# Feed-forward down projection over five PSUM banks, with a chunk-major last block that overlaps the output transposes and stores

A Trainium2 kernel in raw Bass, reviewed for correctness before it was run.

## The reference

~~~python
import jax, jax.numpy as jnp
from jax import lax
import numpy as np
D_MODEL = 1024
BATCH = 1
SEQ = 1024
DEPTH = 1
DEC_BATCH = 8
DEC_SEQ = 1
PAST_LEN = 1024
PAGE_SIZE = 128
MIX_W = D_MODEL
LRU_W = MIX_W // 2
LRU_BLOCKS = 8
LRU_BW = LRU_W // LRU_BLOCKS
CONV_W = 4
LRU_C = 8.0
N_HEADS = 8
HEAD_DIM = (MIX_W - LRU_W) // N_HEADS
ATT_W = N_HEADS * HEAD_DIM
N_KV_HEADS = 2
KV_GROUP = N_HEADS // N_KV_HEADS
ROT_DIM = HEAD_DIM // 4
ROPE_THETA = 500000.0
IDX_HEADS = 4
IDX_DIM = 64
TOPK_MAX = 256
Q_BLOCK = 128
D_FF = -(-8 * D_MODEL // (3 * 256)) * 256
EPS = 1e-6
IN_SIZES = (LRU_W, LRU_W, ATT_W, N_KV_HEADS * HEAD_DIM, N_KV_HEADS * HEAD_DIM,
            IDX_HEADS * IDX_DIM, IDX_DIM, IDX_HEADS)
IN_W = sum(IN_SIZES)
kernel_name = 'hymba_rglru_dsa_decode_step'
def _split_points():
    pts, acc = [], 0
    for s in IN_SIZES[:-1]:
        acc += s
        pts.append(acc)
    return pts
def rms_norm(x, g):
    xf = x.astype(jnp.float32)
    y = xf * lax.rsqrt(jnp.mean(xf * xf, axis=-1, keepdims=True) + EPS)
    return (y * g.astype(jnp.float32)).astype(x.dtype)
def modulate(h, shift, scale):
    return h * (1.0 + scale[:, None, :]) + shift[:, None, :]
def rope_partial(x, pos):
    half = ROT_DIM // 2
    freq = ROPE_THETA ** (-jnp.arange(half, dtype=jnp.float32) / half)
    ang = pos.astype(jnp.float32)[:, None] * freq
    ang = ang.reshape(ang.shape[:1] + (1,) * (x.ndim - 3) + (half,))
    cos, sin = jnp.cos(ang), jnp.sin(ang)
    xr = x[..., :ROT_DIM].astype(jnp.float32)
    x1, x2 = xr[..., :half], xr[..., half:]
    rot = jnp.concatenate([x1 * cos - x2 * sin, x2 * cos + x1 * sin], axis=-1).astype(x.dtype)
    return jnp.concatenate([rot, x[..., ROT_DIM:]], axis=-1)
def causal_conv(x, buf, w, b):
    t = x.shape[1]
    xp = jnp.concatenate([buf.astype(x.dtype), x], axis=1)
    y = b
    for i in range(CONV_W):
        y = y + xp[:, i:i + t] * w[i]
    return y, xp[:, xp.shape[1] - (CONV_W - 1):]
def rg_lru(x, h0, w_ra, b_ra, w_ix, b_ix, lam):
    bsz, t, c = x.shape
    xb = x.reshape(bsz, t, LRU_BLOCKS, LRU_BW)
    r = jax.nn.sigmoid(jnp.einsum('btni,nij->btnj', xb, w_ra).reshape(bsz, t, c) + b_ra)
    gi = jax.nn.sigmoid(jnp.einsum('btni,nij->btnj', xb, w_ix).reshape(bsz, t, c) + b_ix)
    log_a = -LRU_C * jax.nn.softplus(-lam.astype(jnp.float32)) * r.astype(jnp.float32)
    a = jnp.exp(log_a)
    inp = jnp.sqrt(-jnp.expm1(2.0 * log_a)) * gi.astype(jnp.float32) * x.astype(jnp.float32)
    def combine(left, right):
        a_l, b_l = left
        a_r, b_r = right
        return a_l * a_r, a_r * b_l + b_r
    a_cum, b_cum = lax.associative_scan(combine, (a, inp), axis=1)
    h = a_cum * h0.astype(jnp.float32)[:, None, :] + b_cum
    return h.astype(x.dtype), h[:, -1].astype(h0.dtype)
def sparse_attend(q, iq, iw, q_pos, k_all, v_all, ik_all, k_pos, topk):
    bsz, tq = q.shape[:2]
    s = jnp.einsum('bthd,bsd->bths', iq.astype(jnp.float32), ik_all.astype(jnp.float32)) * IDX_DIM ** -0.5
    score = jnp.einsum('bth,bths->bts', iw.astype(jnp.float32), jax.nn.relu(s)) * IDX_HEADS ** -0.5
    causal = k_pos[None, :] <= q_pos[:, None]
    score = jnp.where(causal[None], score, -jnp.inf)
    _, idx = lax.top_k(score, topk)
    valid = jnp.take(k_pos, idx) <= q_pos[None, :, None]
    bi = jnp.arange(bsz)[:, None, None]
    kg = k_all[bi, idx]
    vg = v_all[bi, idx]
    qg = q.reshape(bsz, tq, N_KV_HEADS, KV_GROUP, HEAD_DIM)
    logits = jnp.einsum('btngd,btsnd->btngs', qg.astype(jnp.float32), kg.astype(jnp.float32)) * HEAD_DIM ** -0.5
    logits = jnp.where(valid[:, :, None, None, :], logits, -jnp.inf)
    p = jax.nn.softmax(logits, axis=-1)
    o = jnp.einsum('btngs,btsnd->btngd', p.astype(vg.dtype), vg)
    return o.reshape(bsz, tq, ATT_W)
def hybrid_layer(x, c, pos, conv_buf, h0, past, lw):
    bsz, t = x.shape[:2]
    mod = jax.nn.silu(c) @ lw['ada_w'] + lw['ada_b']
    sh1, sc1, g1, sh2, sc2, g2 = jnp.split(mod, 6, axis=-1)
    h = modulate(rms_norm(x, lw['ln1_g']), sh1, sc1)
    xr, gr, q, k, v, iq, ik, iw = jnp.split(h @ lw['w_in'], _split_points(), axis=-1)
    xc, conv_new = causal_conv(xr, conv_buf, lw['conv_w'], lw['conv_b'])
    hr, h_last = rg_lru(xc, h0, lw['lru_wa'], lw['lru_ba'], lw['lru_wx'], lw['lru_bx'], lw['lru_lambda'])
    out_a = jax.nn.gelu(gr) * hr
    q = rope_partial(rms_norm(q.reshape(bsz, t, N_HEADS, HEAD_DIM), lw['q_norm_g']), pos)
    k = rope_partial(rms_norm(k.reshape(bsz, t, N_KV_HEADS, HEAD_DIM), lw['k_norm_g']), pos)
    v = v.reshape(bsz, t, N_KV_HEADS, HEAD_DIM)
    iq = rope_partial(iq.reshape(bsz, t, IDX_HEADS, IDX_DIM), pos)
    ik = rope_partial(ik, pos)
    if past is None:
        topk = min(TOPK_MAX, t // 4)
        nblk = t // Q_BLOCK
        def to_blocks(a):
            return jnp.moveaxis(a.reshape((bsz, nblk, Q_BLOCK) + a.shape[2:]), 1, 0)
        def one_block(args):
            qb, iqb, iwb, pb = args
            return sparse_attend(qb, iqb, iwb, pb, k, v, ik, pos, topk)
        ob = lax.map(one_block, (to_blocks(q), to_blocks(iq), to_blocks(iw), pos.reshape(nblk, Q_BLOCK)))
        out_b = jnp.moveaxis(ob, 0, 1).reshape(bsz, t, ATT_W)
    else:
        k_past, v_past, ik_past = past
        n_keys = k_past.shape[1] + t
        topk = min(TOPK_MAX, n_keys // 4)
        k_all = jnp.concatenate([k_past.astype(k.dtype), k], axis=1)
        v_all = jnp.concatenate([v_past.astype(v.dtype), v], axis=1)
        ik_all = jnp.concatenate([ik_past.astype(ik.dtype), ik], axis=1)
        k_pos = jnp.arange(n_keys, dtype=jnp.int32)
        out_b = sparse_attend(q, iq, iw, pos, k_all, v_all, ik_all, k_pos, topk)
    mix = jnp.concatenate([rms_norm(out_a, lw['gn_lru_g']), rms_norm(out_b, lw['gn_att_g'])], axis=-1) @ lw['w_out']
    x = x + g1[:, None, :] * mix
    h2 = modulate(rms_norm(x, lw['ln2_g']), sh2, sc2)
    ff = (jax.nn.silu(h2 @ lw['w_gate']) * (h2 @ lw['w_up'])) @ lw['w_down']
    x = x + g2[:, None, :] * ff
    return x, (k, v, ik, h_last, conv_new)
def setup_inputs(seed: int = 0) -> dict:
    key = jax.random.key(seed)
    ks = jax.random.split(key, 40)
    f32 = jnp.float32
    def nrm(k, shape, scale):
        return jax.random.normal(k, shape, f32) * scale
    def gain(k, shape):
        return 1.0 + 0.01 * jax.random.normal(k, shape, f32)
    n_pages = PAST_LEN // PAGE_SIZE
    n_used = DEC_BATCH * n_pages
    n_pool = n_used + (n_used + 3) // 4
    page_table = jax.random.permutation(ks[0], n_pool)[:n_used].reshape(DEC_BATCH, n_pages).astype(jnp.int32)
    u = jax.random.uniform(ks[1], (DEPTH, LRU_W), f32, 0.9, 0.999)
    base = u ** (1.0 / LRU_C)
    lru_lambda = jnp.log(base) - jnp.log1p(-base)
    return {
        'x_prompt': nrm(ks[2], (BATCH, SEQ, D_MODEL), 1.0),
        'x_sample': nrm(ks[3], (DEC_BATCH, DEC_SEQ, D_MODEL), 1.0),
        'cache_k': nrm(ks[4], (DEPTH, n_pool, PAGE_SIZE, N_KV_HEADS, HEAD_DIM), 1.0),
        'cache_v': nrm(ks[5], (DEPTH, n_pool, PAGE_SIZE, N_KV_HEADS, HEAD_DIM), 1.0),
        'cache_ik': nrm(ks[6], (DEPTH, n_pool, PAGE_SIZE, IDX_DIM), 1.0),
        'state_h': nrm(ks[7], (DEPTH, DEC_BATCH, LRU_W), 0.5),
        'state_conv': nrm(ks[8], (DEPTH, DEC_BATCH, CONV_W - 1, LRU_W), 1.0),
        'page_table': page_table,
        'c_prompt': nrm(ks[9], (BATCH, D_MODEL), 1.0),
        'c_sample': nrm(ks[10], (DEC_BATCH, D_MODEL), 1.0),
        'ada_w': nrm(ks[11], (DEPTH, D_MODEL, 6 * D_MODEL), 0.5 * D_MODEL ** -0.5),
        'ada_b': nrm(ks[12], (DEPTH, 6 * D_MODEL), 0.01),
        'ln1_g': gain(ks[13], (DEPTH, D_MODEL)),
        'w_in': nrm(ks[14], (DEPTH, D_MODEL, IN_W), D_MODEL ** -0.5),
        'conv_w': nrm(ks[15], (DEPTH, CONV_W, LRU_W), CONV_W ** -0.5),
        'conv_b': nrm(ks[16], (DEPTH, LRU_W), 0.01),
        'lru_wa': nrm(ks[17], (DEPTH, LRU_BLOCKS, LRU_BW, LRU_BW), LRU_BW ** -0.5),
        'lru_ba': nrm(ks[18], (DEPTH, LRU_W), 0.01),
        'lru_wx': nrm(ks[19], (DEPTH, LRU_BLOCKS, LRU_BW, LRU_BW), LRU_BW ** -0.5),
        'lru_bx': nrm(ks[20], (DEPTH, LRU_W), 0.01),
        'lru_lambda': lru_lambda,
        'q_norm_g': gain(ks[21], (DEPTH, HEAD_DIM)),
        'k_norm_g': gain(ks[22], (DEPTH, HEAD_DIM)),
        'gn_lru_g': gain(ks[23], (DEPTH, LRU_W)),
        'gn_att_g': gain(ks[24], (DEPTH, ATT_W)),
        'w_out': nrm(ks[25], (DEPTH, MIX_W, D_MODEL), MIX_W ** -0.5),
        'ln2_g': gain(ks[26], (DEPTH, D_MODEL)),
        'w_gate': nrm(ks[27], (DEPTH, D_MODEL, D_FF), D_MODEL ** -0.5),
        'w_up': nrm(ks[28], (DEPTH, D_MODEL, D_FF), D_MODEL ** -0.5),
        'w_down': nrm(ks[29], (DEPTH, D_FF, D_MODEL), D_FF ** -0.5),
    }
def reference(x_prompt, x_sample, cache_k, cache_v, cache_ik, state_h, state_conv, page_table,
              c_prompt, c_sample, ada_w, ada_b, ln1_g, w_in, conv_w, conv_b, lru_wa, lru_ba,
              lru_wx, lru_bx, lru_lambda, q_norm_g, k_norm_g, gn_lru_g, gn_att_g, w_out, ln2_g,
              w_gate, w_up, w_down):
    bsz, t = x_prompt.shape[:2]
    dbsz, dt = x_sample.shape[:2]
    n_pages = page_table.shape[1]
    past_len = n_pages * PAGE_SIZE
    pos_p = jnp.arange(t, dtype=jnp.int32)
    pos_s = past_len + jnp.arange(dt, dtype=jnp.int32)
    yp, ys = x_prompt, x_sample
    st_p, st_s = [], []
    for l in range(DEPTH):
        lw = {'ada_w': ada_w[l], 'ada_b': ada_b[l], 'ln1_g': ln1_g[l], 'w_in': w_in[l],
              'conv_w': conv_w[l], 'conv_b': conv_b[l], 'lru_wa': lru_wa[l], 'lru_ba': lru_ba[l],
              'lru_wx': lru_wx[l], 'lru_bx': lru_bx[l], 'lru_lambda': lru_lambda[l],
              'q_norm_g': q_norm_g[l], 'k_norm_g': k_norm_g[l], 'gn_lru_g': gn_lru_g[l],
              'gn_att_g': gn_att_g[l], 'w_out': w_out[l], 'ln2_g': ln2_g[l],
              'w_gate': w_gate[l], 'w_up': w_up[l], 'w_down': w_down[l]}
        zero_buf = jnp.zeros((bsz, CONV_W - 1, LRU_W), x_prompt.dtype)
        zero_h = jnp.zeros((bsz, LRU_W), state_h.dtype)
        yp, sp = hybrid_layer(yp, c_prompt, pos_p, zero_buf, zero_h, None, lw)
        past = (cache_k[l][page_table].reshape(dbsz, past_len, N_KV_HEADS, HEAD_DIM),
                cache_v[l][page_table].reshape(dbsz, past_len, N_KV_HEADS, HEAD_DIM),
                cache_ik[l][page_table].reshape(dbsz, past_len, IDX_DIM))
        ys, ss = hybrid_layer(ys, c_sample, pos_s, state_conv[l], state_h[l], past, lw)
        st_p.append(sp)
        st_s.append(ss)
    k_prompt = jnp.stack([s[0] for s in st_p])
    v_prompt = jnp.stack([s[1] for s in st_p])
    ik_prompt = jnp.stack([s[2] for s in st_p])
    h_prompt = jnp.stack([s[3] for s in st_p])
    conv_prompt = jnp.stack([s[4] for s in st_p])
    k_sample = jnp.stack([s[0] for s in st_s])
    v_sample = jnp.stack([s[1] for s in st_s])
    ik_sample = jnp.stack([s[2] for s in st_s])
    h_sample = jnp.stack([s[3] for s in st_s])
    conv_sample = jnp.stack([s[4] for s in st_s])
    return (yp, ys, k_prompt, v_prompt, ik_prompt, h_prompt, conv_prompt,
            k_sample, v_sample, ik_sample, h_sample, conv_sample)
_drawn_inputs = setup_inputs
def setup_inputs(seed=0):
    import zlib
    import numpy as np
    out = dict(_drawn_inputs(seed))
    spreads = {}
    factors = {'lru_ba': 28.348,
     'lru_bx': 8.0,
     'q_norm_g': 8.0,
     'k_norm_g': 7.06,
     'gn_lru_g': 45.143,
     'gn_att_g': 47.725,
     'ln2_g': 31.167}
    for name, (base, spread) in spreads.items():
        noise = np.random.default_rng([zlib.crc32(name.encode()), seed]).standard_normal(out[name].shape)
        drawn = base * np.exp(spread * noise) if base else spread * noise
        out[name] = __import__('jax').numpy.asarray(drawn.astype(out[name].dtype))
    for name, factor in factors.items():
        out[name] = (out[name] * factor).astype(out[name].dtype)
    return out
~~~

## The kernel before

This version passed the check below.

Parts that the change does not touch are left out, as marked.

~~~python
from contextlib import ExitStack
import numpy as np
import concourse.bass as bass
from concourse import mybir
P = 128
ALU = mybir.AluOpType
ACT = mybir.ActivationFunctionType
AX = mybir.AxisListType
F32 = mybir.dt.float32
F32R = mybir.dt.float32r
BF16 = mybir.dt.bfloat16
I32 = mybir.dt.int32
D = 1024
KD = D // P
T = 1024
NB = 8
NTOK = T + NB
NCH = 3
CW = NTOK // NCH
TAIL = CW - NB
NTT = T // P
ALLT = NTT + 1
LRU = 512
LT = LRU // P
NH, NKV, HD = 8, 2, 64
GRP = NH // NKV
IH = 4
TOPK = 256
QK = NH * HD + NKV * HD
IQK = IH * HD + HD + IH
HALF = 8
PG = 8
NPOOL = 80
NKEY = PG * P + 1
DFF = 2816
FT = DFF // P
EPS = 1e-6
C_LRU = 8.0
SCALE = HD ** -0.5
NEG = -1.0e30
FIRST_SEL = TOPK // P
C_ID, C_CAUS, C_ONE, C_E4, C_E4T, C_M4, C_E8, C_E8T, C_ROPE = 0, 128, 256, 384, 416, 424, 428, 492, 500
C_SEL = C_ROPE + ALLT * 2 * HALF
C_ALL = C_SEL + 9
V_LN1, V_LN2, V_CW, V_CB, V_BA, V_BX, V_LAM, V_GL, V_GA, V_ADA = 0, 8, 16, 32, 36, 40, 44, 48, 52, 56
V_ALL = 104
CHUNKS = [(1792, IQK), (1024, 384), (1408, 384)]
NU_LRU, NU_OUT = 8, 8
U_OUT = NU_LRU
U_FFN = NU_LRU + NU_OUT
FB = FT // 2
UPB = 6
SLOTS = 3
U_ALL = U_FFN + FB * UPB
S_OFF = {}
_o = 0
for _i in range(FIRST_SEL, NTT):
    S_OFF[_i] = _o
    _o += P * (_i + 1)
S_DEC = _o
S_ALL = _o + NKEY
SEL = [(i, P, P * (i + 1), S_OFF[i]) for i in range(FIRST_SEL, NTT)] + [(NTT, NB, NKEY, S_DEC)]
NSEL = len(SEL)
SEL_ACT = 4
KEY_BITS = 32
ADA = 12
ADA_1 = 4
NG = NTT * NKV
def tile_of(n):
    return n // NKV
def first_item(n):
    return 1 + key_count(n) + min(n + 1, NG - 1)
def q_item(n):
    return 0 if n == 0 else first_item(n - 1) - 1
def key_count(n):
    return sum(tile_of(q) + 1 for q in range(n))
def halves(w):
    return [(a, min(512, w - a)) for a in range(0, w, 512)]
def build(nc, a, o):
    ctx = ExitStack()
    with ctx:
        def sb(name, shape, dt=F32):
            return ctx.enter_context(nc.sbuf_tensor(name, shape, dt))
        def sem(name):
            return ctx.enter_context(nc.semaphore(name))
        consts = sb("consts", [P, C_ALL])
        ident = consts[:, C_ID:C_ID + P]
        caus = consts[:, C_CAUS:C_CAUS + P]
        ones = consts[:, C_ONE:C_ONE + P]
        vec = sb("vec", [P, V_ALL])
        stT = sb("stT", [P, P])
        gqk = sb("gqk", [P, 2, HD])
        cT = sb("cT", [P, KD, 32])
        mod = sb("mod", [P, 48, 1 + NB])
        g1p = sb("g1p", [P, KD, 1 + NB])
        wbd = sb("wbd", [P, 2, LT, P])
# ... lines 97 to 119 left out
        RH, RP = base, base + 2 * KD * NTOK * 4
        size = 2 * KD * NTOK * 4 + 133504
        ctx.enter_context(nc.sbuf_tensor("arena", [P, size // 4], F32))
        def at(name, shape, off, dt=F32):
            return nc.alloc_sbuf_tensor_at(name, shape, dt, offset=off)
        A_X = RP + 100480
# ... lines 126 to 147 left out
        RING = RP + 60352
# ... lines 149 to 183 left out
        lrow = at("lrow", [80, P], RP + 132544)
        attT = at("attT", [P, ALLT, LT, P], RP)
        kpg = [at(f"kpg{i}", [P, PG, P], RING + 4096 * i) for i in range(NB)]
        vpg = [at(f"vpg{i}", [P, PG, P], Q5 + 8192 + 4096 * i if i < 2 else RH + 34816 + 4096 * (i - 2))
               for i in range(NB)]
        kbT = [at(f"kbT{i}", [P, NKEY], RH + 16384 + 4160 * i) for i in range(2)]
        qb = at("qb", [P, NB, 72], RH + 24704)
        knew = at("knew", [P, NB], RH + 27008)
        dlg = at("dlg", [64, NKEY], RH + 27072)
        dpT = at("dpT", [P, PG, 64], RH + 31232)
        ddg = at("ddg", [64, 64], RH + 33280)
        ptl = at("ptl", [NB, 64], RH + 33536)
        nsq = [at(f"nsq{i}", [P, NTOK], RP + 39328 + 4160 * i) for i in range(2)]
        nr = [at(f"nr{i}", [P, NTOK], RP + 47648 + 4160 * i) for i in range(2)]
        nt = [at("nt", [P, NTOK], RP + 55968), nsq[0]]
        mixH = at("mixH", [P, KD, NTOK], RH, F32R)
        mixL = at("mixL", [P, KD, NTOK], RH + KD * NTOK * 4, F32R)
        h2H = at("h2H", [P, KD, NTOK], RH, F32R)
        h2L = at("h2L", [P, KD, NTOK], RH + KD * NTOK * 4, F32R)
        aH = at("aH", [P, 4, NTOK], RP, F32R)
        aL = at("aL", [P, 4, NTOK], RP + 16512, F32R)
        sg = at("sg", [P, NTOK], RP + 33024)
        af = at("af", [P, NTOK], RP + 47648)
        yo = [at(f"yo{i}", [P, D], RP + 39328 + 4096 * i) for i in range(2)]
        ps = ctx.enter_context(nc.psum_tensor("ps", [P, 8, 512], F32))
        spill = nc.dram_tensor("x_feature_major", (P, KD, NTOK), F32).ap()
        def wide(b):
            return ps[:, b:b + 3, 0:CW]
        def cols(ap):
            return ap.rearrange("p (c n) -> p c n", c=NCH)
        s_const = sem("const_loaded")
        s_small = sem("small_loaded")
        s_wbd0 = sem("gate_weights_cleared")
        s_wbd = sem("gate_weights_loaded")
        s_x = [sem(f"x_loaded{i}") for i in range(NTT)]
        s_ada = [sem(f"ada_loaded{i}") for i in range(3)]
        s_adb = [sem(f"ada_late_loaded{i}") for i in range(2)]
        s_adp = sem("ada_product")
        s_row = sem("ada_row_evacuated")
        s_modk = sem("ada_columns")
        s_csi = sem("c_silu_done")
        s_tr = sem("x_transposed")
# ... lines 226 to 318 left out
        s_xback = sem("x_reloaded")
        s_res = sem("residual_added")
        s_sq2 = sem("squares2_ready")
        s_su2 = sem("squares2_used")
        s_v2 = sem("variance2_ready")
        s_r2 = sem("root2_ready")
        s_t2 = sem("norm2_ready")
        s_h2 = sem("high2_ready")
        s_l2 = sem("low2_ready")
        s_sg = sem("gate_silu")
        s_af = sem("ffn_product")
        s_aH = sem("ffn_high")
        s_aL = sem("ffn_low")
        s_dn = sem("down_product")
        s_dne = sem("down_added")
        s_yt = sem("y_transposed")
        s_yea = sem("y_evacuated")
        s_y = sem("y_final")
        s_yst = [sem(f"y_stored{i}") for i in range(2)]
        s_out = sem("outputs_stored")
        w_in = a["w_in"][0]
        gate_src = a["w_gate"][0].rearrange("(k p) n -> p k n", p=P)
        up_src = a["w_up"][0].rearrange("(k p) n -> p k n", p=P)
        out_src = a["w_out"][0].rearrange("(k p) n -> p k n", p=P)
        in_src = w_in.rearrange("(k p) n -> p k n", p=P)
        ada_src = a["ada_w"][0].rearrange("(k p) n -> p k n", p=P)
        block = ctx.enter_context(nc.Block())
        @block.sync
        def _(sp):
            sp.dma_start(consts[:], a["consts"]).then_inc(s_const, 16)
            sp.dma_start(c_in[0:1, :], a["c_prompt"]).then_inc(s_small, 16)
            sp.dma_start(c_in[1:1 + NB, :], a["c_sample"]).then_inc(s_small, 16)
            sp.dma_start(xs_in[:], a["x_sample"].rearrange("b t d -> (b t) d")).then_inc(s_small, 16)
            for name, row, n in (("ln1_g", V_LN1, 8), ("ln2_g", V_LN2, 8), ("conv_b", V_CB, 4), ("lru_ba", V_BA, 4),
                                 ("lru_bx", V_BX, 4), ("lru_lambda", V_LAM, 4), ("gn_lru_g", V_GL, 4),
                                 ("gn_att_g", V_GA, 4), ("ada_b", V_ADA, 48)):
                sp.dma_start(vrows[row:row + n, :], a[name][0].rearrange("(r f) -> r f", f=P)).then_inc(s_small, 16)
# ... lines 356 to 377 left out
            sp.wait_ge(s_l, KD + 1)
            sp.dma_start(spill, xT[:]).then_inc(s_spill, 16)
            sp.wait_ge(s_cL, 1)
            load_chunk(2)
# ... lines 382 to 408 left out
            sp.dma_start(o["conv_sample"][0, :, 0:2, :], a["state_conv"][0, :, 1:3, :]).then_inc(s_out, 16)
            def load_unit(u, src, first=False):
                if u >= SLOTS:
                    sp.wait_ge(s_wL, u - SLOTS + 1)
                sp.dma_start(wraw[u % SLOTS][:], src).then_inc(s_wr[u % SLOTS], 16)
            sp.wait_ge(s_dsc, 1)
            sp.wait_ge(s_qkr, 1)
# ... lines 416 to 419 left out
            for j in range(ADA_1, ADA):
                if j >= ADA_1 + 2:
                    sp.wait_ge(s_adp, j - 1)
                sp.dma_start(adb[j % 2][:], ada_src[:, :, j * 512:(j + 1) * 512]).then_inc(s_adb[j % 2], 16)
            def pages(dst, name, ready, b):
                for g in range(PG):
                    page = sp.value_load(pt_sb[0:1, b * PG + g:b * PG + g + 1], min_val=0, max_val=NPOOL - 1)
# ... lines 427 to 449 left out
            sp.wait_ge(s_hd, NG)
            sp.dma_start(xT[:, 0:3, :], spill[:, 0:3, :]).then_inc(s_xback, 16)
            sp.wait_ge(s_xback, 16)
            sp.wait_ge(s_gL, LT)
            sp.dma_start(xT[:, 3:KD, :], spill[:, 3:KD, :]).then_inc(s_xback, 16)
            for n in range(3, NU_OUT):
                load_unit(U_OUT + n, out_src[:, :, n * P:(n + 1) * P])
            def load_ffn(u, slot, k, f0, n=0):
                sp.wait_ge(s_wL, n + (u - SLOTS + 1))
                if k < 4:
                    src = (gate_src, up_src)[k % 2][:, :, bass.ds(f0 * P + (k // 2) * P, P)]
                    sp.dma_start(wraw[slot][:], src).then_inc(s_wr[slot], 16)
                else:
                    src = a["w_down"][0][bass.ds(f0 * P + (k - 4) * P, P), :]
                    sp.dma_start(wraw[slot][:].rearrange("p k n -> p (k n)"), src).then_inc(s_wr[slot], 16)
            for k in range(4):
                load_ffn(U_FFN + k, (U_FFN + k) % SLOTS, k, 0)
            with sp.Fori(0, FB // 2) as i:
                for b in range(2):
                    for k in range(UPB):
                        u = U_FFN + 4 + UPB * b + k
                        load_ffn(u, u % SLOTS, k, i * 4 + (2 + 2 * b if k < 4 else 2 * b), i * (2 * UPB))
            for k in range(4, 6):
                u = U_ALL - 6 + k
                load_ffn(u, u % SLOTS, k, FT - 2)
            for i in range(ALLT):
                sp.wait_ge(s_yea, 2 * i + 2)
                if i < NTT:
                    sp.dma_start(o["y_prompt"][0, i * P:(i + 1) * P, :], yo[i % 2][:]).then_inc(s_yst[i % 2], 16)
                else:
                    sp.dma_start(o["y_sample"].rearrange("b t d -> (b t) d"),
                                 yo[i % 2][0:NB, :]).then_inc(s_yst[i % 2], 16)
            sp.wait_ge(s_yst[0], 16 * 5)
            sp.wait_ge(s_yst[1], 16 * 4)
            sp.wait_ge(s_ikst, 16 * 2)
            sp.wait_ge(s_kvst, 16 * 4)
            sp.wait_ge(s_out, 16 * 5)
        @block.gpsimd
        def _(pool):
            pool.memset(wbd[:], 0.0).then_inc(s_wbd0, 1)
            pool.wait_ge(s_wbd0, 1)
            for gate, name in enumerate(("lru_wa", "lru_wx")):
                for h in range(2):
                    pool.dma_start(wbd[h * 64:(h + 1) * 64, gate, :, h * 64:(h + 1) * 64],
                                   a[name][0].rearrange("(c h) i j -> h i c j", h=2)[h]).then_inc(s_wbd, 16)
            for j, (c0, w) in enumerate(CHUNKS):
                pool.wait_ge(s_cH, j + 1)
                if j == 1:
                    pool.wait_ge(s_spill, 16)
                if j == 2:
                    pool.wait_ge(s_pj, 9)
                pool.tensor_tensor(cL[j % 2][:, :, 0:w], craw[j % 2][:, :, 0:w],
                                   cH[j % 2][:, :, 0:w].bitcast(F32), ALU.subtract).then_inc(s_cL, 1)
            def low(u, n=0):
                s = u % SLOTS
                pool.wait_ge(s_wH, n + (u + 1))
                pool.tensor_tensor(wL[s][:], wraw[s][:], wH[s][:].bitcast(F32), ALU.subtract).then_inc(s_wL, 1)
            for u in range(NU_LRU):
                low(u)
# ... lines 509 to 538 left out
        def _(act):
            A = nc.scalar.activation
# ... lines 541 to 551 left out
            def ada_row(j, rows):
                act.wait_ge(s_adp, j + 1)
                if j >= 2:
                    act.wait_ge(s_modk, j - 1)
                nc.scalar.copy(rows[j % 2][:], ps[:, 3 + j % 2, :]).then_inc(s_row, 1)
            for d in range(KD):
                if d >= 2:
                    act.wait_ge(s_squ, d - 1)
                A(sq[d % 2][:], xT[:, d, :], ACT.Square).then_inc(s_sq, 1)
            for j in range(ADA_1):
                ada_row(j, mrow)
            def chunk_high(j):
# ... lines 564 to 569 left out
                if j == 2:
                    act.wait_ge(s_pj, 9)
                nc.scalar.copy(cH[j % 2][:, :, 0:w], craw[j % 2][:, :, 0:w]).then_inc(s_cH, 1)
            chunk_high(0)
            act.wait_ge(s_var, 1)
            A(rb[:], rb[:], ACT.Sqrt).then_inc(s_rt, 1)
            act.wait_ge(s_t, 1)
            nc.scalar.copy(hH[:, :, T:NTOK], samp[:]).then_inc(s_h, 1)
            for d in range(KD):
                act.wait_ge(s_t, d + 2)
                A(hH[:, d, 0:T], tt[d % 2][:, 0:T], ACT.Identity, bias=mod[:, d, 0:1]).then_inc(s_h, 1)
            chunk_high(1)
            for n in range(0, 27, 2):
# ... lines 583 to 589 left out
                if j == 0:
                    nc.scalar.copy(iqk[0:m, i, :], ps[0:m, n % 6, 0:IQK]).then_inc(s_pja, 1)
                elif j == 1:
                    nc.scalar.copy(qk[0:m, i, 0:384], ps[0:m, n % 6, 0:384]).then_inc(s_pja, 1)
                else:
                    nc.scalar.copy(qk[0:m, i, 384:QK], ps[0:m, n % 6, 0:256]).then_inc(s_pja, 1)
                    nc.scalar.copy(vt[0:m, i, :], ps[0:m, n % 6, 256:384]).then_inc(s_pja, 1)
            act.drain()
            act.wait_ge(s_iqr, 1)
            for i in range(NTT):
# ... lines 600 to 608 left out
                if i >= FIRST_SEL + 2:
                    act.wait_ge(s_sc, IH * (i - 1 - FIRST_SEL))
                nc.scalar.copy(iqT[s][:], ps[:, 4 + s, :].rearrange("p (h t) -> p h t", h=IH)).then_inc(s_ite, 1)
                nc.scalar.copy(ikT[:, :, i * P:(i + 1) * P],
                               ps[:, 6 + s, 0:256].rearrange("p (r t) -> p r t", r=2)).then_inc(s_ikte, 1)
# ... lines 614 to 632 left out
            def high(u):
                s = u % SLOTS
                act.wait_ge(s_wr[s], 16 * (u // SLOTS + 1))
                if u >= SLOTS:
                    act.wait_ge(s_un, u - SLOTS + 1)
                nc.scalar.copy(wH[s][:], wraw[s][:]).then_inc(s_wH, 1)
            def signs(r):
                act.wait_ge(s_thr, r + 1)
# ... lines 641 to 648 left out
            for u in range(NU_LRU):
# ... lines 650 to 656 left out
                if u % 2 == 0:
                    nc.scalar.copy(cols(xr[:, c, 3:3 + NTOK]), wide(0)).then_inc(s_lev, 1)
                else:
                    A(cols(gel[:, c, :]), wide(3), ACT.Gelu_apprx_tanh).then_inc(s_lev, 1)
# ... lines 661 to 719 left out
            for n in range(NG):
# ... lines 721 to 723 left out
                for step in range(max(GRP, i + 1)):
                    if step <= i:
                        item, kb = first_item(n) + step, key_count(n) + step
                        act.wait_ge(s_bt, item + 1)
                        if kb >= 4:
                            act.wait_ge(s_pv, kb - 3)
                        nc.scalar.copy(pT[kb % 4][:], ps[:, 4 + item % 2, :]).then_inc(s_bte, 1)
                    if n + 1 < NG and step < GRP:
                        exponential(GRP * (n + 1) + step)
                if n % 2 == 0 and i + 1 < NTT:
                    q_high(i + 1)
            for b in range(NB):
# ... lines 736 to 738 left out
                s = b % 2
                nc.scalar.copy(kbT[s][:, 0:1024], ps[:, 4:6, :].rearrange("p b n -> p (b n)")).then_inc(s_dke, 1)
                if b == 0:
                    act.wait_ge(s_dqe, 2)
                nc.scalar.copy(kbT[s][:, 1024:1025], knew[:, b:b + 1]).then_inc(s_dke, 1)
            for c in range(LT):
                if c >= 2:
# ... lines 746 to 763 left out
            for n in range(8):
                act.wait_ge(s_gt, n + 1)
                nc.scalar.copy(mixH[:, n, :], nt[n % 2][:]).then_inc(s_gH, 1)
            for u in range(U_OUT + 3, U_FFN + 3):
                high(u)
            for d in range(KD):
                if d == 0:
                    act.wait_ge(s_res, KD + 1)
                if d >= 2:
                    act.wait_ge(s_su2, d - 1)
                A(nsq[d % 2][:], xT[:, d, :], ACT.Square).then_inc(s_sq2, 1)
            act.wait_ge(s_v2, 1)
            A(nr[0][:], nr[0][:], ACT.Sqrt).then_inc(s_r2, 1)
            act.wait_ge(s_t2, 1)
            nc.scalar.copy(h2H[:, :, T:NTOK], samp[:]).then_inc(s_h2, 1)
            for d in range(KD):
                act.wait_ge(s_t2, d + 2)
                A(h2H[:, d, 0:T], nt[d % 2][:, 0:T], ACT.Identity, bias=mod[:, 24 + d, 0:1]).then_inc(s_h2, 1)
            def split(u, i=None):
                s = u % SLOTS
                act.wait_ge(s_wr[s], (i * 64 if i is not None else 0) + 16 * (u // SLOTS + 1))
                nc.scalar.copy(wH[s][:], wraw[s][:]).then_inc(s_wH, 1)
            def slot_free(k, b, i=None):
                n4 = i * 8 if i is not None else 0
                n24 = i * 48 if i is not None else 0
                act.wait_ge(s_un, n4 + (U_FFN + 4 * b + (0, 0, 0, 1, 2, 3)[k]))
                if k in (1, 2):
                    act.wait_ge(s_dn, n24 + (24 * (b - 1) + 1))
            def gate_act(f, par, b, i=None):
                n2 = i * 4 if i is not None else 0
                n4 = i * 8 if i is not None else 0
                act.wait_ge(s_un, n4 + (U_FFN + 4 * b + 2 * f + 1))
                act.wait_ge(s_af, n2 + (2 * b + f + 1))
                A(cols(sg[:]), wide(0), ACT.Silu).then_inc(s_sg, 1)
            def product_high(f, par, b, i=None):
                n2 = i * 4 if i is not None else 0
                act.wait_ge(s_af, n2 + (2 * b + f + 2))
                nc.scalar.copy(aH[:, 2 * par + f, :], af[:]).then_inc(s_aH, 1)
            act.drain().then_inc(s_sg, 1)
            gate_act(0, 0, 0)
            high(U_FFN + 3)
# ... lines 805 to 808 left out
            split(U_FFN + 4)
            with act.Fori(0, FB // 2) as i:
                for q in range(2):
                    b, par, u = 1 + q, (1 + q) % 2, U_FFN + 4 + UPB * q
                    for k in (1, 2):
                        slot_free(k, b, i)
                        split(u + k, i)
                    gate_act(0, par, b, i)
                    slot_free(3, b, i)
                    split(u + 3, i)
                    product_high(0, par, b, i)
                    slot_free(4, b, i)
                    split(u + 4, i)
                    gate_act(1, par, b, i)
                    slot_free(5, b, i)
                    split(u + 5, i)
                    product_high(1, par, b, i)
                    slot_free(0, b + 1, i)
                    split(u + 6, i)
            act.wait_ge(s_dn, 24 * (FB - 1) + 1)
            split(U_ALL - 1)
            for i in range(ALLT):
                m = P if i < NTT else NB
                act.wait_ge(s_yt, 2 * i + 1)
                if i >= 2:
                    act.wait_ge(s_yst[i % 2], 16 * (i // 2))
                nc.scalar.copy(yo[i % 2][0:m, 0:512], ps[0:m, 2 * (i % 2), :]).then_inc(s_yea, 1)
                act.wait_ge(s_yt, 2 * i + 2)
                nc.scalar.copy(yo[i % 2][0:m, 512:D], ps[0:m, 2 * (i % 2) + 1, :]).then_inc(s_yea, 1)
        @block.vector
        def _(dve):
            V = nc.vector
            def stt(out, in0, scalar, in1, op0, op1):
                return V.scalar_tensor_tensor(out=out, in0=in0, scalar=scalar, in1=in1, op0=op0, op1=op1)
            V.memset(cT[:], 0.0)
            for g in range(1, 16, 2):
                dve.wait_ge(s_tr, g + 1)
                i, hf = g // 2, g % 2
                V.tensor_copy(xT[:, 4 * hf:4 * hf + 4, i * P:(i + 1) * P],
                              ps[:, g % 4, :].rearrange("p (k t) -> p k t", k=4)).then_inc(s_xtv, 1)
            dve.wait_ge(s_mt, 1)
            V.tensor_copy(xT[:, :, T:NTOK], ps[:, 4, 0:64].rearrange("p (k b) -> p k b", k=KD)).then_inc(s_mte, 1)
            dve.wait_ge(s_mt, 2)
            V.tensor_copy(cT[:, :, 0:1 + NB], ps[:, 7, 0:72].rearrange("p (k b) -> p k b", k=KD)).then_inc(s_mte, 1)
            dve.wait_ge(s_mt, 3)
            V.tensor_copy(vec[:], ps[:, 5, 0:V_ALL])
            V.tensor_copy(stT[:], ps[:, 5, 128:256])
            V.tensor_copy(gqk[:], ps[:, 5, 256:384].rearrange("p (g d) -> p g d", g=2))
            dve.drain()
            lam = vec[:, V_LAM:V_LAM + LT]
            stt(sp2[:, 0, :], lam, -1.0, lam, ALU.mult, ALU.max).then_inc(s_mte, 1)
            e_, z_, acc_ = sp2[:, 0, :], sp2[:, 1, :], sp2[:, 2, :]
            dve.wait_ge(s_exl, 1)
# ... lines 862 to 897 left out
            dve.wait_ge(s_squ, KD)
            def variance(dst, banks, n):
                V.tensor_scalar(cols(dst), wide(banks), 1.0 / n, EPS, ALU.mult, ALU.add)
            variance(rb[:], 0, D)
            dve.drain().then_inc(s_var, 1)
            dve.wait_ge(s_rt, 1)
            def modulated(rr, t, high_t, low_t, shift_at, s_t, s_h, s_l):
# ... lines 905 to 909 left out
                dve.drain()
                V.tensor_tensor(samp[:], samp[:], mod[:, shift_at:shift_at + KD, 1:], ALU.add).then_inc(s_t, 1)
                def scaled(d):
                    stt(t[d % 2][:, 0:T], xT[:, d, 0:T], g1p[:, d, 0:1], rr[:, 0:T],
# ... lines 914 to 965 left out
            for i in range(NTT):
# ... lines 967 to 974 left out
                if i >= FIRST_SEL:
                    w = P * (i + 1)
                    sc = score[:, S_OFF[i]:S_OFF[i] + w]
                    for h in range(IH):
# ... lines 979 to 983 left out
                        else:
                            stt(sc, relu[g % 2][:, 0:w], iw, sc, ALU.mult, ALU.add).then_inc(s_sa, 1)
                        dve.drain()
                    V.tensor_tensor(sc[:, w - P:w], sc[:, w - P:w], caus, ALU.add)
# ... lines 988 to 1125 left out
            def root_input(c):
# ... lines 1127 to 1131 left out
                dve.drain()
                stt(gt[:], h, 1.0, gt[:], ALU.add, ALU.mult).then_inc(s_lu, 1)
            def scan(c):
                ga, gg, gt = gates[c % 2]
# ... lines 1136 to 1267 left out
            def group_scaled(n):
# ... lines 1269 to 1271 left out
                if n < 4:
                    stt(t[:], gel[:, c, :], gain, nr[0][:], ALU.mult, ALU.mult).then_inc(s_gt, 1)
                else:
                    stt(t[:, 0:T].rearrange("p (t n) -> p t n", t=NTT), attT[:, 0:NTT, c, :], gain,
# ... lines 1276 to 1307 left out
            dve.drain()
            V.memset(samp2[:], 0.0).then_inc(s_v2, 1)
            dve.wait_ge(s_r2, 1)
            modulated(nr[0], nt, h2H, h2L, 24, s_t2, s_h2, s_l2)
            dve.drain()
            dve.drain().then_inc(s_af, 1)
            dve.drain().then_inc(s_dne, 1)
            def product(f, b, i=None):
                n2 = i * 4 if i is not None else 0
                n4 = i * 8 if i is not None else 0
                dve.drain()
                dve.wait_ge(s_sg, n2 + (2 * b + f + 2))
                dve.wait_ge(s_un, n4 + (U_FFN + 4 * b + 2 * f + 2))
                V.tensor_tensor(cols(af[:]), wide(3), cols(sg[:]), ALU.mult).then_inc(s_af, 1)
            def product_low(f, par, b, i=None):
                n2 = i * 4 if i is not None else 0
                dve.wait_ge(s_aH, n2 + (2 * b + f + 1))
                V.tensor_tensor(aL[:, 2 * par + f, :], af[:], aH[:, 2 * par + f, :].bitcast(F32),
                                ALU.subtract).then_inc(s_aL, 1)
            def down_add(q, b, i=None):
                n, c = q // NCH, q % NCH
                n24 = i * 48 if i is not None else 0
                w = CW if c < 2 else TAIL
                dve.wait_ge(s_dn, n24 + (24 * b + q + 2))
                xp = xT[:, n, c * CW:c * CW + w]
                if c == 2:
                    V.tensor_tensor(samp2[:, n, :], samp2[:, n, :], ps[:, 6 + q % 2, TAIL:CW], ALU.add)
                stt(xp, ps[:, 6 + q % 2, 0:w], mod[:, 40 + n, 0:1], xp, ALU.mult, ALU.add).then_inc(s_dne, 1)
            for f in range(2):
                product(f, 0)
                product_low(f, 0, 0)
            with dve.Fori(0, FB // 2) as i:
                for t in range(2):
                    b, par = 1 + t, (1 + t) % 2
                    product(0, b, i)
                    product_low(0, par, b, i)
                    product(1, b, i)
                    for q in range(24):
                        if q == 6:
                            product_low(1, par, b, i)
                        down_add(q, b - 1, i)
            dve.drain()
            for q in range(24):
                down_add(q, FB - 1)
            dve.drain()
            sample_residual(40, samp2)
            dve.drain().then_inc(s_y, 1)
        @block.tensor
        def _(pe):
            mm, tr = pe.matmul, pe.transpose
            pe.wait_ge(s_const, 16)
            for i in range(NTT):
                pe.wait_ge(s_x[i], 16)
                for hf in range(2):
                    g = 2 * i + hf
                    if g >= 4:
                        pe.wait_ge((s_xta, s_xtv)[g % 2], (g - 4) // 2 + 1)
                    for k in range(4):
                        ins = tr(ps[:, g % 4, k * P:(k + 1) * P], xin[:, i, (4 * hf + k) * P:(4 * hf + k + 1) * P],
                                 ident)
                    ins.then_inc(s_tr, 1)
            pe.wait_ge(s_small, 16 * 18)
            for k in range(KD):
                ins = tr(ps[:, 4, k * 8:k * 8 + 8], xs_in[:, k * P:(k + 1) * P], ident[0:NB, 0:NB])
            ins.then_inc(s_mt, 1)
            pe.wait_ge(s_csi, 1)
            for k in range(KD):
                ins = tr(ps[:, 7, k * 9:9 + k * 9], c_si[:, k * P:(k + 1) * P], ident[0:9, 0:9])
            ins.then_inc(s_mt, 1)
            tr(ps[:, 5, 0:V_ALL], vrows[:], ident[0:V_ALL, 0:V_ALL])
            tr(ps[:, 5, 128:256], strows[:], ident)
            mm(ps[:, 5, 256:384], ones[0:1, :], grow[0:1, :], start=True, stop=True).then_inc(s_mt, 1)
            def ada_product(j, chunk, loaded, count):
                pe.wait_ge(loaded, 16 * count)
# ... lines 1382 to 1387 left out
                ins.then_inc(s_adp, 1)
            def ada_columns(j, rows, bank):
                pe.wait_ge(s_row, j + 1)
                for q in range(4):
# ... lines 1392 to 1464 left out
            mm(ps[0:32, 7, 64:68], consts[0:NB, C_E4:C_E4 + 32], iqk[0:NB, NTT, IH * HD + HD:IQK],
               start=True, stop=True).then_inc(s_diw, 1)
            pe.wait_ge(s_re, IH * (NTT - FIRST_SEL))
            def decode_index(b):
# ... lines 1469 to 1503 left out
            for u in range(NU_LRU):
                pe.wait_ge(s_wL, u + 1)
                if u >= 2:
                    pe.wait_ge(s_lev, u - 1)
# ... lines 1508 to 1524 left out
            pe.wait_ge(s_lh, LT)
            tr(ps[0:80, 3, 0:P], lasts[:], ident).then_inc(s_lt, 1)
            kst = stk[:].rearrange("p h r d -> p (h r d)").rearrange("p (s k r n) -> p s k r n", s=2, k=NKV, r=2)
            for i in range(NTT):
# ... lines 1529 to 1591 left out
            for c in range(4):
                tr(ps[:, 7, c * 8:c * 8 + 8], qk[0:NB, NTT, c * P:(c + 1) * P], ident[0:NB, 0:NB])
            tr(ps[:, 7, 32:40], qk[0:NB, NTT, NH * HD:QK], ident[0:NB, 0:NB]).then_inc(s_dqt, 1)
            pe.wait_ge(s_sel, NSEL)
            for c, (n0, n) in enumerate(halves(NKEY)):
# ... lines 1597 to 1618 left out
            for g in range(PG):
                tr(ps[:, 3, g * 64:(g + 1) * 64], dlg[:, g * P:(g + 1) * P], ident[0:64, 0:64])
            mm(ps[0:NB, 4, 0:64], consts[0:64, C_E8T:C_E8T + NB], ddg[:], start=True, stop=True).then_inc(s_dpt, 1)
            pe.wait_ge(s_dpe, 1)
            mm(ps[:, 0, 0:64], vt[0:NB, NTT, :], ptl[:], start=True, stop=False, skip_group_check=True)
            for b in range(NB):
                pe.wait_ge(s_vpg[b], 16 * PG)
                for g in range(PG):
                    ins = mm(ps[:, 0, 8 * b:8 * b + 8], vpg[b][:, g, :], dpT[:, g, 8 * b:8 * b + 8],
                             start=False, stop=(g == PG - 1), skip_group_check=True)
                ins.then_inc(s_dpu, 1)
            stats(nsq, s_gsq, s_gsu, 1, LT, first=LT, per=2)
            for n in range(NU_OUT):
                u = U_OUT + n
                pe.wait_ge(s_wL, u + 1)
                if n >= 2:
                    pe.wait_ge(s_res, n - 1)
                unit(u, mixH, mixL, 3 * (n % 2), s_gL if n == 0 else None)
            stats(nsq, s_sq2, s_su2, 0, KD)
            pe.sem_inc(s_dn, 1)
            def gate_up(u, b, i=None):
                n12 = i * (2 * UPB) if i is not None else 0
                n2 = i * 4 if i is not None else 0
                for k in range(4):
                    pe.wait_ge(s_wL, n12 + (u + k + 1))
                    pe.wait_ge((s_sg, s_af)[k % 2], n2 + (2 * b + k // 2 + 1))
                    unit(u + k, h2H, h2L, 3 * (k % 2), s_l2 if b == 0 and k == 0 else None, 1)
            def down(u, par, b, i=None):
                n12 = i * (2 * UPB) if i is not None else 0
                n2 = i * 4 if i is not None else 0
                n24 = i * 48 if i is not None else 0
                pe.wait_ge(s_wL, n12 + (u + 2))
                pe.wait_ge(s_aL, n2 + (2 * b + 2))
                for n in range(KD):
                    for c in range(NCH):
                        q = n * NCH + c
                        pe.wait_ge(s_dne, n24 + (24 * b + max(q - 1, 0) + 1))
                        dst = ps[:, 6 + q % 2, 0:CW]
                        cc = slice(c * CW, (c + 1) * CW)
                        for f in range(2):
                            s = (u + f) % SLOTS
                            mm(dst, wH[s][:, n, :], aH[:, 2 * par + f, cc], start=(f == 0), stop=False)
                            mm(dst, wH[s][:, n, :], aL[:, 2 * par + f, cc], start=False, stop=False)
                            ins = mm(dst, wL[s][:, n, :], aH[:, 2 * par + f, cc], start=False, stop=(f == 1))
                        ins.then_inc(s_dn, 1)
            gate_up(U_FFN, 0)
            with pe.Fori(0, FB // 2) as i:
                for q in range(2):
                    u = U_FFN + 4 + UPB * q
                    gate_up(u, 1 + q, i)
                    down(u + 4, q % 2, q, i)
            down(U_ALL - 2, 0, FB - 1)
            pe.wait_ge(s_y, 1)
            for i in range(ALLT):
                m = P if i < NTT else NB
                for hf in range(2):
                    if i >= 2:
                        pe.wait_ge(s_yea, 2 * (i - 2) + hf + 1)
                    for k in range(4):
                        ins = tr(ps[0:m, 2 * (i % 2) + hf, k * P:(k + 1) * P], xT[:, 4 * hf + k, i * P:i * P + m],
                                 ident)
                    ins.then_inc(s_yt, 1)
_INS = ['x_prompt', 'x_sample', 'cache_k', 'cache_v', 'cache_ik', 'state_h', 'state_conv', 'page_table',
        'c_prompt', 'c_sample', 'ada_w', 'ada_b', 'ln1_g', 'w_in', 'conv_w', 'conv_b', 'lru_wa', 'lru_ba',
        'lru_wx', 'lru_bx', 'lru_lambda', 'q_norm_g', 'k_norm_g', 'gn_lru_g', 'gn_att_g', 'w_out', 'ln2_g',
        'w_gate', 'w_up', 'w_down']
_OUTS = [('y_prompt', (1, T, D)), ('y_sample', (NB, 1, D)),
         ('k_prompt', (1, 1, T, NKV, HD)), ('v_prompt', (1, 1, T, NKV, HD)), ('ik_prompt', (1, 1, T, HD)),
         ('h_prompt', (1, 1, LRU)), ('conv_prompt', (1, 1, 3, LRU)),
         ('k_sample', (1, NB, 1, NKV, HD)), ('v_sample', (1, NB, 1, NKV, HD)), ('ik_sample', (1, NB, 1, HD)),
         ('h_sample', (1, NB, LRU)), ('conv_sample', (1, NB, 3, LRU))]
def table():
    c = np.zeros((P, C_ALL), np.float32)
    r = np.arange(P)
    c[:, C_ID:C_ID + P] = np.eye(P)
    c[:, C_CAUS:C_CAUS + P] = np.where(r[None, :] <= r[:, None], 0.0, -3.0e38)
    c[:, C_ONE:C_ONE + P] = 1.0
    c[0:8, C_E4:C_E4 + 32] = np.repeat(np.eye(8), 4, axis=1)
    c[0:32, C_E4T:C_E4T + 8] = np.repeat(np.eye(8), 4, axis=0)
    c[0:32, C_M4:C_M4 + 4] = np.tile(np.eye(4), (8, 1))
    c[0:8, C_E8:C_E8 + 64] = np.repeat(np.eye(8), 8, axis=1)
    c[0:64, C_E8T:C_E8T + 8] = np.repeat(np.eye(8), 8, axis=0)
    freq = (np.float32(500000.0) ** (-np.arange(HALF, dtype=np.float32) / np.float32(HALF))).astype(np.float32)
    pos = np.full((ALLT, P), T, np.float32)
    pos[:NTT] = np.arange(T).reshape(NTT, P)
    ang = (pos[:, :, None] * freq).astype(np.float32).astype(np.float64)
# ... lines 1705 to 1708 left out
def kernel(**inputs):
# ... lines 1710 to 1715 left out
    for name in _INS:
        x = _np.ascontiguousarray(inputs[name])
        arrays["in_" + name] = x
        ins[name] = nc.dram_tensor("in_" + name, x.shape, _mybir.dt.from_np(x.dtype), kind="ExternalInput").ap()
    x = table()
    arrays["in_consts"] = x
    ins["consts"] = nc.dram_tensor("in_consts", x.shape, _mybir.dt.from_np(x.dtype), kind="ExternalInput").ap()
    for name, shape in _OUTS:
        outs[name] = nc.dram_tensor("out_" + name, shape, _mybir.dt.float32, kind="ExternalOutput").ap()
# ... lines 1725 to 1728 left out
~~~

## The change

The down projection used to alternate between two PSUM banks, so TensorE waited often for VectorE's residual add. The new code rotates through five banks by borrowing the three gate banks once the gate activation has read them. The last down block runs token chunk by token chunk, so finished token tiles can be transposed and stored while later chunks are still being multiplied. Each of the nine output tiles gets its own staging buffer in the retired normalised-activation area, and VectorE shares the final evacuation with ScalarE.

~~~diff
--- before.py
+++ after.py
@@ -62,8 +62,11 @@
 SEL = [(i, P, P * (i + 1), S_OFF[i]) for i in range(FIRST_SEL, NTT)] + [(NTT, NB, NKEY, S_DEC)]
 NSEL = len(SEL)
 SEL_ACT = 4
 KEY_BITS = 32
+Y_SPLIT = 5
+Y_AFTER = (10, 13, 17, 19, 21)
+DN_BANKS = (6, 7, 0, 1, 2)
 ADA = 12
 ADA_1 = 4
 NG = NTT * NKV
 def tile_of(n):
@@ -73,8 +76,10 @@
 def q_item(n):
     return 0 if n == 0 else first_item(n - 1) - 1
 def key_count(n):
     return sum(tile_of(q) + 1 for q in range(n))
+def down_bank(q):
+    return DN_BANKS[(q - 22) % 5]
 def halves(w):
     return [(a, min(512, w - a)) for a in range(0, w, 512)]
 def build(nc, a, o):
     ctx = ExitStack()
@@ -203,9 +208,9 @@
         aH = at("aH", [P, 4, NTOK], RP, F32R)
         aL = at("aL", [P, 4, NTOK], RP + 16512, F32R)
         sg = at("sg", [P, NTOK], RP + 33024)
         af = at("af", [P, NTOK], RP + 47648)
-        yo = [at(f"yo{i}", [P, D], RP + 39328 + 4096 * i) for i in range(2)]
+        yo = [at(f"yo{i}", [P, D], RH + 4096 * i) for i in range(ALLT)]
         ps = ctx.enter_context(nc.psum_tensor("ps", [P, 8, 512], F32))
         spill = nc.dram_tensor("x_feature_major", (P, KD, NTOK), F32).ap()
         def wide(b):
             return ps[:, b:b + 3, 0:CW]
@@ -333,9 +338,10 @@
         s_dne = sem("down_added")
         s_yt = sem("y_transposed")
         s_yea = sem("y_evacuated")
         s_y = sem("y_final")
-        s_yst = [sem(f"y_stored{i}") for i in range(2)]
+        s_yev = sem("y_evacuated_dve")
+        s_yst = sem("y_stored")
         s_out = sem("outputs_stored")
         w_in = a["w_in"][0]
         gate_src = a["w_gate"][0].rearrange("(k p) n -> p k n", p=P)
         up_src = a["w_up"][0].rearrange("(k p) n -> p k n", p=P)
@@ -472,16 +478,17 @@
             for k in range(4, 6):
                 u = U_ALL - 6 + k
                 load_ffn(u, u % SLOTS, k, FT - 2)
             for i in range(ALLT):
-                sp.wait_ge(s_yea, 2 * i + 2)
+                sp.wait_ge(s_yea, 2 * i + 2 if i < Y_SPLIT else Y_SPLIT + i + 1)
+                if i >= Y_SPLIT:
+                    sp.wait_ge(s_yev, i - Y_SPLIT + 1)
                 if i < NTT:
-                    sp.dma_start(o["y_prompt"][0, i * P:(i + 1) * P, :], yo[i % 2][:]).then_inc(s_yst[i % 2], 16)
+                    sp.dma_start(o["y_prompt"][0, i * P:(i + 1) * P, :], yo[i][:]).then_inc(s_yst, 16)
                 else:
                     sp.dma_start(o["y_sample"].rearrange("b t d -> (b t) d"),
-                                 yo[i % 2][0:NB, :]).then_inc(s_yst[i % 2], 16)
-            sp.wait_ge(s_yst[0], 16 * 5)
-            sp.wait_ge(s_yst[1], 16 * 4)
+                                 yo[i][0:NB, :]).then_inc(s_yst, 16)
+            sp.wait_ge(s_yst, 16 * ALLT)
             sp.wait_ge(s_ikst, 16 * 2)
             sp.wait_ge(s_kvst, 16 * 4)
             sp.wait_ge(s_out, 16 * 5)
         @block.gpsimd
@@ -829,13 +836,12 @@
             split(U_ALL - 1)
             for i in range(ALLT):
                 m = P if i < NTT else NB
                 act.wait_ge(s_yt, 2 * i + 1)
-                if i >= 2:
-                    act.wait_ge(s_yst[i % 2], 16 * (i // 2))
-                nc.scalar.copy(yo[i % 2][0:m, 0:512], ps[0:m, 2 * (i % 2), :]).then_inc(s_yea, 1)
-                act.wait_ge(s_yt, 2 * i + 2)
-                nc.scalar.copy(yo[i % 2][0:m, 512:D], ps[0:m, 2 * (i % 2) + 1, :]).then_inc(s_yea, 1)
+                nc.scalar.copy(yo[i][0:m, 0:512], ps[0:m, 2 * (i % 3), :]).then_inc(s_yea, 1)
+                if i < Y_SPLIT:
+                    act.wait_ge(s_yt, 2 * i + 2)
+                    nc.scalar.copy(yo[i][0:m, 512:D], ps[0:m, 2 * (i % 3) + 1, :]).then_inc(s_yea, 1)
         @block.vector
         def _(dve):
             V = nc.vector
             def stt(out, in0, scalar, in1, op0, op1):
@@ -1323,17 +1329,18 @@
                 n2 = i * 4 if i is not None else 0
                 dve.wait_ge(s_aH, n2 + (2 * b + f + 1))
                 V.tensor_tensor(aL[:, 2 * par + f, :], af[:], aH[:, 2 * par + f, :].bitcast(F32),
                                 ALU.subtract).then_inc(s_aL, 1)
-            def down_add(q, b, i=None):
-                n, c = q // NCH, q % NCH
+            def down_add(q, b, i=None, by_chunk=False):
+                n, c = (q % KD, q // KD) if by_chunk else (q // NCH, q % NCH)
                 n24 = i * 48 if i is not None else 0
                 w = CW if c < 2 else TAIL
+                bank = 6 + q % 2 if by_chunk else down_bank(q)
                 dve.wait_ge(s_dn, n24 + (24 * b + q + 2))
                 xp = xT[:, n, c * CW:c * CW + w]
                 if c == 2:
-                    V.tensor_tensor(samp2[:, n, :], samp2[:, n, :], ps[:, 6 + q % 2, TAIL:CW], ALU.add)
-                stt(xp, ps[:, 6 + q % 2, 0:w], mod[:, 40 + n, 0:1], xp, ALU.mult, ALU.add).then_inc(s_dne, 1)
+                    V.tensor_tensor(samp2[:, n, :], samp2[:, n, :], ps[:, bank, TAIL:CW], ALU.add)
+                stt(xp, ps[:, bank, 0:w], mod[:, 40 + n, 0:1], xp, ALU.mult, ALU.add).then_inc(s_dne, 1)
             for f in range(2):
                 product(f, 0)
                 product_low(f, 0, 0)
             with dve.Fori(0, FB // 2) as i:
@@ -1347,12 +1354,16 @@
                             product_low(1, par, b, i)
                         down_add(q, b - 1, i)
             dve.drain()
             for q in range(24):
-                down_add(q, FB - 1)
+                down_add(q, FB - 1, by_chunk=True)
             dve.drain()
             sample_residual(40, samp2)
             dve.drain().then_inc(s_y, 1)
+            for i in range(Y_SPLIT, ALLT):
+                m = P if i < NTT else NB
+                dve.wait_ge(s_yt, 2 * i + 2)
+                V.tensor_copy(yo[i][0:m, 512:D], ps[0:m, 2 * (i % 3) + 1, :]).then_inc(s_yev, 1)
         @block.tensor
         def _(pe):
             mm, tr = pe.matmul, pe.transpose
             pe.wait_ge(s_const, 16)
@@ -1648,37 +1659,61 @@
                 n2 = i * 4 if i is not None else 0
                 n24 = i * 48 if i is not None else 0
                 pe.wait_ge(s_wL, n12 + (u + 2))
                 pe.wait_ge(s_aL, n2 + (2 * b + 2))
+                pe.wait_ge(s_sg, n2 + (2 * b + 5))
                 for n in range(KD):
                     for c in range(NCH):
                         q = n * NCH + c
-                        pe.wait_ge(s_dne, n24 + (24 * b + max(q - 1, 0) + 1))
-                        dst = ps[:, 6 + q % 2, 0:CW]
+                        pe.wait_ge(s_dne, n24 + (24 * b + max(q - 4, 0) + 1))
+                        dst = ps[:, down_bank(q), 0:CW]
                         cc = slice(c * CW, (c + 1) * CW)
                         for f in range(2):
                             s = (u + f) % SLOTS
                             mm(dst, wH[s][:, n, :], aH[:, 2 * par + f, cc], start=(f == 0), stop=False)
                             mm(dst, wH[s][:, n, :], aL[:, 2 * par + f, cc], start=False, stop=False)
                             ins = mm(dst, wL[s][:, n, :], aH[:, 2 * par + f, cc], start=False, stop=(f == 1))
                         ins.then_inc(s_dn, 1)
+                pe.wait_ge(s_dne, n24 + (24 * b + 22 + 1))
             gate_up(U_FFN, 0)
             with pe.Fori(0, FB // 2) as i:
                 for q in range(2):
                     u = U_FFN + 4 + UPB * q
                     gate_up(u, 1 + q, i)
                     down(u + 4, q % 2, q, i)
-            down(U_ALL - 2, 0, FB - 1)
-            pe.wait_ge(s_y, 1)
-            for i in range(ALLT):
+            def y_transposed(i):
                 m = P if i < NTT else NB
+                done = KD if i < 2 else 2 * KD if i < 5 else 3 * KD
+                pe.wait_ge(s_dne, 24 * (FB - 1) + done + 1)
+                if i == NTT:
+                    pe.wait_ge(s_y, 1)
                 for hf in range(2):
-                    if i >= 2:
-                        pe.wait_ge(s_yea, 2 * (i - 2) + hf + 1)
+                    if 3 <= i < 3 + Y_SPLIT:
+                        pe.wait_ge(s_yea, 2 * (i - 3) + hf + 1)
+                    elif i >= 3 + Y_SPLIT:
+                        pe.wait_ge(s_yea, Y_SPLIT + i - 2)
+                        pe.wait_ge(s_yev, i - 2 - Y_SPLIT)
                     for k in range(4):
-                        ins = tr(ps[0:m, 2 * (i % 2) + hf, k * P:(k + 1) * P], xT[:, 4 * hf + k, i * P:i * P + m],
+                        ins = tr(ps[0:m, 2 * (i % 3) + hf, k * P:(k + 1) * P], xT[:, 4 * hf + k, i * P:i * P + m],
                                  ident)
                     ins.then_inc(s_yt, 1)
+            u = U_ALL - 2
+            pe.wait_ge(s_wL, u + 2)
+            pe.wait_ge(s_aL, 2 * FB)
+            for q in range(24):
+                n, c = q % KD, q // KD
+                pe.wait_ge(s_dne, 24 * (FB - 1) + max(q - 1, 0) + 1)
+                for f in range(2):
+                    s = (u + f) % SLOTS
+                    dst, cc = ps[:, 6 + q % 2, 0:CW], slice(c * CW, (c + 1) * CW)
+                    mm(dst, wH[s][:, n, :], aH[:, f, cc], start=(f == 0), stop=False)
+                    mm(dst, wH[s][:, n, :], aL[:, f, cc], start=False, stop=False)
+                    ins = mm(dst, wL[s][:, n, :], aH[:, f, cc], start=False, stop=(f == 1))
+                ins.then_inc(s_dn, 1)
+                if q in Y_AFTER:
+                    y_transposed(Y_AFTER.index(q))
+            for i in range(len(Y_AFTER), ALLT):
+                y_transposed(i)
 _INS = ['x_prompt', 'x_sample', 'cache_k', 'cache_v', 'cache_ik', 'state_h', 'state_conv', 'page_table',
         'c_prompt', 'c_sample', 'ada_w', 'ada_b', 'ln1_g', 'w_in', 'conv_w', 'conv_b', 'lru_wa', 'lru_ba',
         'lru_wx', 'lru_bx', 'lru_lambda', 'q_norm_g', 'k_norm_g', 'gn_lru_g', 'gn_att_g', 'w_out', 'ln2_g',
         'w_gate', 'w_up', 'w_down']
~~~

## The check

The check is the build for the chip, then a run in the instruction-level simulator with its race detector on. The run must end, and the outputs must be finite and agree with the reference within bounds. The ways it can end:

A. it passes
B. a data race: two accesses to the same memory (SBUF, PSUM or DRAM) that nothing orders, a PSUM bank conflict among them
C. a semaphore race: a wait that different increments can meet, or an increment or clear that is not ordered with a wait and can change what the wait sees
D. deadlock or hang: instructions wait on each other for ever, whether the build finds the cycle, the simulator stops, or the run times out
E. NaN or inf turns up in an output or on the way
F. wrong values: finite, but they differ from the reference by more than the check allows
G. a read of memory that was never written or still holds another tile's data, or an access out of bounds
H. the build refuses the kernel: no space, an operand or instruction that the hardware rules do not allow, or a check of the builder such as low-precision accumulation
I. the chip stops the program with an error

## The review, before the run

**Borrowed banks 0, 1, 2.** The place that deserves the least trust is `DN_BANKS = (6, 7, 0, 1, 2)`, because gate units write banks 0–2 and ScalarE reads them.
- Entry: `pe.wait_ge(s_sg, n2 + (2 * b + 5))`. `s_sg` starts at 1 from the drain and gains two per block. After `gate_act(1, b+1)` it is 2b+5, so the last Silu read is over. For the final trip (i=4, b=1) the wait is 16+2+5=23, and 1+2·11=23.
- Rotation: `(q - 22) % 5` gives banks 1, 2, 6, 7, 0, 1, … for q=0, 1, 2, …, so q reuses the bank of q−5. Add q of block b leaves `s_dne` at 24b+q+2. The wait 24b+(q−4)+1 therefore means add q−5 is done.
- For q≤4 the wait is 24b+1, which means the whole previous block has been added.
- Exit: q=19, 20, 21 use banks 0, 1, 2. The wait `24 * b + 22 + 1` covers add 21. Adds 22 and 23 read banks 6 and 7, which `gate_up` does not touch.
- The up banks 3–5 are not used by the loop's down projection.

The Trainium skill's PSUM page makes any overlap of two engines on one bank and quadrant an error. The waits above leave none.

**Deadlock in the loop.** `gate_act(1, b+1)` needs only units of `gate_up(b+1)` and `product(0, b+1)`, all ahead of `down(b)`. The existing `s_wL` wait for unit u+5 already implied it, since ScalarE issues that split after the Silu. Adds 0–21 of block b need no later gate unit.

**Last block.** PE and DVE use the same mapping, n=q%8 and c=q//8, with banks 6+q%2. Q=0 and q=1 wait for 241, all of block 9. Q≥2 waits for add q−2. Slots 80%3=2 and 81%3=0 match the splits. `aH[:, f]` is parity 0 for block 10. `s_aL` ≥ 22 is unchanged.

**Early transposes against adds.** CW is 344. Tiles 0 and 1 end at column 256 and need chunk 0: 240+8+1=249, add 7. Tiles 2–4 end at 640, below 688, and need 257. Tiles 5–7 need 265, exactly 1+24·11. Later adds write disjoint columns. `sample_residual` may run beside tiles 5–7, but the sample columns start at 1024; tile 8 waits for `s_y`. `Y_AFTER` places each transpose after the matmuls whose adds it awaits, so PE cannot block itself.

**Transpose banks.** Tile i uses banks 2(i%3) and 2(i%3)+1.
- First use of banks 0–2 follows the block 9 adds and the last Silu. First use of banks 3–5 follows `product(1,10)`, through `s_af`, `s_aH` and `s_aL`.
- Tiles 3–7 wait for `s_yea` 2(i−3)+hf+1, with tiles 0–4 evacuated entirely by ScalarE.
- Tile 8 waits for `s_yea` 11 and `s_yev` 1, the two halves of tile 5. DVE reaches that copy once `s_yt` is 12, so no cycle forms.
- From tile 5, ScalarE reads even banks and VectorE odd ones.

**Staging and stores.** The nine `yo` tiles take 36,864 bytes of the 66,048 held by `h2H` and `h2L`. The last readers are `gate_up` units, earlier in PE order than the `s_yt` increments that release the writers. No tile is reused. SP waits 2i+2 for i<5, then i+6 plus `s_yev` i−4, matching the producers. The Trainium skill's DMA page warns against partial waits on a semaphore shared by DMAs in flight; the only wait on `s_yst` is the total, 144.

**Numerics and initialisation.** Each product's accumulation order is unchanged. Only the order across disjoint outputs moves. The sample tile writes and stores rows 0–7 only. Each down group opens with a start flag and closes before a transpose is issued.

Residual risk lies in unseen lines and in how finely the detector treats strided accesses.

A 89%, B 5%, C 1%, D 2%, E 0.5%, F 1%, G 0.5%, H 1%, I 0%.

Forecast: A.

## The result

The version passed the check. It also gave the right result on a Trainium2 chip.

## Why

The version passed the simulator with its race detector on and gave the right result on a Trainium2 chip. No run leaves out a wait, so each slip named below is reasoned from the code and not run.

**Borrowed banks, entry.** The loop's down projection writes banks 0, 1 and 2, which ScalarE reads as `wide(0)` in `gate_act`. The order comes from `pe.wait_ge(s_sg, n2 + (2 * b + 5))`. `s_sg` begins at 1 and gains two per block, so it reaches 2b+5 when the last Silu of block b+1 is done. The first new q, q=0, goes straight to bank 1, so this read must be over first. The wait on `s_wL` also stands behind that Silu, because ScalarE issues the split of unit u+5 after `gate_act(1, …)`. Whether the new `s_sg` wait alone is needed is not settled.

**Borrowed banks, rotation.** `down_bank(q)` repeats every five. Add q of block b leaves `s_dne` at 24b+q+2. The wait `n24 + (24 * b + max(q - 4, 0) + 1)` equals 24b+q−3 for q≥5, the value after add q−5, the last reader of that bank. For q≤4 it is 24b+1, the value after every add of the earlier blocks. With `q - 5` in place of `q - 4`, PE could overwrite a bank whose add was still pending.

**Borrowed banks, exit.** Q=19, 20 and 21 use banks 0, 1 and 2. The wait `n24 + (24 * b + 22 + 1)` is the value after add 21. Without it the next `gate_up` could start on bank 0 before those adds: its `s_wL` wait concerns weights, its first `s_sg` wait is already met, and nothing shown there waits for the adds.

**Last block.** PE and VectorE both use n=q%8, c=q//8 and bank 6+q%2. Q=0 and q=1 wait for 241, which is every add of blocks 0 to 9. Had only one side changed to chunk-major order, the counts would still match and the values would be wrong.

**Transposes against adds.** Tiles 0–1 end at column 256, within chunk 0 (344 columns). Tiles 2–4 end at 640, within chunk 1 (688). Tiles 5–7 need the last add, 265. For tiles 0–4 the matmul just before already waited as far: q=10 waited for 250 against 249, q=17 for 257 against 257. For tile 5 the `s_dne` wait does real work, since q=23 waited only for 263; tiles 6 and 7 follow it in PE order. Tile 8 waits for `s_y`.

**Transpose banks.** Tile i uses the banks of tile i−3. Tiles 3–7 wait for `s_yea` 2(i−3)+hf+1; tile 8 waits for `s_yea` 11 and `s_yev` 1, the two evacuations of tile 5. First use of banks 3–5 follows `product(1, …)` of block 10 through `s_aL` ≥ 22.

**No circular wait.** In PE order tiles 5–7 precede the wait for `s_y`. In VectorE order `s_y` precedes the wait for `s_yt` 12. VectorE therefore releases PE's tile 8 without needing it.

**Staging.** Nine separate `yo` tiles replace two, so dropping ScalarE's wait on `s_yst` is safe: no tile is written twice. They take 36,864 of 66,048 bytes of `h2H` and `h2L`, whose last readers shown, the gate and up matmuls, precede every `s_yt` increment in PE order. The single wait on `s_yst` is the full total, 144.

**Not settled.** The body of `sample_residual` is among the left-out lines; that it stays clear of columns below 1024 is inferred from its name and the pass. The runs shown do not say whether the change is faster.

## On a chip

The Trainium skill's PSUM page says that the hardware does not arbitrate two engines on one bank and quadrant, and that colliding reads can return wrong data. The bank order here therefore has to hold under real timing too, and the chip's right result supports that without proving it for every timing. The handover waits rest on the code shown.

## The review in hindsight

The forecast was right. The deciding step was turning each `s_dne` wait into "add q−5 is done" and "add 21 is done" and setting those against the bank list from `(q - 22) % 5`. That closed both the rotation and the return of banks 0–2 to `gate_up`.

One real gap remains in the review. For c == 2 each add reads the bank twice, first into `samp2` and then in the `stt`, and only the `stt` carries the `s_dne` increment. The release of the bank therefore relies on VectorE finishing the `samp2` read first. The old code relied on the same thing, so the change adds no new kind of risk here, but the review never mentions it.

The statement that "the sample columns start at 1024" fixes where the columns are, not what `sample_residual` writes; that body is left out. The review's closing remark about unseen lines covers it only in general.

## What to carry to other kernels

When an accumulator rotation borrows banks from another phase, check three handovers with numbers: entry after the old reader, reuse within the rotation, and exit before the old writer returns. When a loop order changes on the producer, confirm that the consumer changed its index mapping and bank choice in the same way, because the semaphore counts alone can still match. When a reuse wait is deleted, confirm that the buffer is now written only once or that another wait orders the rewrite, and that the earlier readers of its storage are done.
